# Size and zero padding of the SBUF row buffer that feeds the three-tap short convolution

A Trainium2 kernel in Tile, reviewed for correctness before it was run.

## The reference

~~~python
import jax, jax.numpy as jnp
from jax import lax
import numpy as np
D_MODEL = 1024
BATCH = 1
SEQ = 1024
DEPTH = 1
DEC_BATCH = 1
DEC_SEQ = 256
PAST_LEN = 128
N_MIXERS = 2
CONV_WIDTH = 3
MLSTM_HEADS = 8
QK_DIM = D_MODEL // (2 * MLSTM_HEADS)
V_DIM = D_MODEL // MLSTM_HEADS
QK_W = MLSTM_HEADS * QK_DIM
MLSTM_PROJ = 2 * QK_W + 2 * D_MODEL + 4 * MLSTM_HEADS
CHUNK = 128
D_FF = -(-8 * D_MODEL // (3 * 256)) * 256
EPS = 1e-6
kernel_name = "hybrid_conv_mlstm_bidir_encoder"
def rms_norm(x, g):
    xf = x.astype(jnp.float32)
    y = xf * lax.rsqrt(jnp.mean(xf * xf, axis=-1, keepdims=True) + EPS)
    return (y * g.astype(jnp.float32)).astype(x.dtype)
def short_conv_mixer(x, w_in, conv_w, w_out):
    S = x.shape[1]
    b, c, v = jnp.split(x @ w_in, 3, axis=-1)
    u = c * v
    pad = CONV_WIDTH // 2
    up = jnp.pad(u, ((0, 0), (pad, pad), (0, 0)))
    conv = sum(up[:, j:j + S] * conv_w[j] for j in range(CONV_WIDTH))
    return (b * conv) @ w_out
def mlstm_chunkwise(q, k, v, log_i, log_f):
    Bn, H, S, dk = q.shape
    dv = v.shape[-1]
    nc = S // CHUNK
    def to_chunks(a):
        return jnp.moveaxis(a.reshape((Bn, H, nc, CHUNK) + a.shape[3:]), 2, 0)
    xs = tuple(map(to_chunks, (q, k, v, log_i, log_f)))
    lower = jnp.tril(jnp.ones((CHUNK, CHUNK), dtype=bool))
    def step(carry, xs_c):
        C, n, m = carry
        qb, kb, vb, ib, fb = xs_c
        bcum = jnp.cumsum(fb, axis=-1)
        dmat = bcum[..., :, None] - bcum[..., None, :] + ib[..., None, :]
        dmat = jnp.where(lower, dmat, -jnp.inf)
        m_inter = bcum + m[..., None]
        m_t = jnp.maximum(m_inter, jnp.max(dmat, axis=-1))
        w_intra = jnp.exp(dmat - m_t[..., None])
        w_inter = jnp.exp(m_inter - m_t)
        scores = jnp.einsum('bhtd,bhsd->bhts', qb, kb) * w_intra
        num = (jnp.einsum('bhts,bhsv->bhtv', scores, vb)
               + w_inter[..., None] * jnp.einsum('bhtd,bhdv->bhtv', qb, C))
        den = jnp.sum(scores, axis=-1) + w_inter * jnp.einsum('bhtd,bhd->bht', qb, n)
        h = num / jnp.maximum(jnp.abs(den), jnp.exp(-m_t))[..., None]
        b_last = bcum[..., -1]
        d_last = b_last[..., None] - bcum + ib
        m_new = jnp.maximum(b_last + m, jnp.max(d_last, axis=-1))
        w_s = jnp.exp(d_last - m_new[..., None])
        decay = jnp.exp(b_last + m - m_new)
        C_new = decay[..., None, None] * C + jnp.einsum('bhs,bhsd,bhsv->bhdv', w_s, kb, vb)
        n_new = decay[..., None] * n + jnp.einsum('bhs,bhsd->bhd', w_s, kb)
        return (C_new, n_new, m_new), h
    init = (jnp.zeros((Bn, H, dk, dv), jnp.float32),
            jnp.zeros((Bn, H, dk), jnp.float32),
            jnp.zeros((Bn, H), jnp.float32))
    _, hs = lax.scan(step, init, xs)
    return jnp.moveaxis(hs, 0, 2).reshape(Bn, H, S, dv)
def mlstm_mixer(x, w_in, b_gate, norm_g, w_out):
    Bn, S, _ = x.shape
    H = MLSTM_HEADS
    proj = x @ w_in
    q, k, v, o, gates = jnp.split(
        proj, [QK_W, 2 * QK_W, 2 * QK_W + D_MODEL, 2 * QK_W + 2 * D_MODEL], axis=-1)
    def heads(a, d):
        return a.reshape(Bn, S, H, d).transpose(0, 2, 1, 3).astype(jnp.float32)
    qh = heads(q, QK_DIM) * (QK_DIM ** -0.5)
    kh = heads(k, QK_DIM)
    vh = heads(v, V_DIM)
    g = (gates.astype(jnp.float32) + b_gate.astype(jnp.float32)).transpose(0, 2, 1)
    i_f, f_f, i_b, f_b = jnp.split(g, 4, axis=1)
    h_fwd = mlstm_chunkwise(qh, kh, vh, i_f, jax.nn.log_sigmoid(f_f))
    flip = lambda a: jnp.flip(a, axis=2)
    h_bwd = flip(mlstm_chunkwise(flip(qh), flip(kh), flip(vh), flip(i_b),
                                 flip(jax.nn.log_sigmoid(f_b))))
    h = h_fwd + h_bwd
    h = h * lax.rsqrt(jnp.mean(h * h, axis=-1, keepdims=True) + EPS)
    h = h.transpose(0, 2, 1, 3).reshape(Bn, S, D_MODEL) * norm_g.astype(jnp.float32)
    h = (jax.nn.sigmoid(o.astype(jnp.float32)) * h).astype(x.dtype)
    return h @ w_out
def swiglu(x, w_in, w_out):
    gate, up = jnp.split(x @ w_in, 2, axis=-1)
    return (jax.nn.silu(gate) * up) @ w_out
def trunk(x, norms, conv_w_in, conv_w, conv_w_out,
          mlstm_w_in, mlstm_b_gate, mlstm_norm, mlstm_w_out, ffn_w_in, ffn_w_out):
    for i in range(DEPTH):
        j = i // N_MIXERS
        h = rms_norm(x, norms[i, 0])
        if i % N_MIXERS == 0:
            mix = short_conv_mixer(h, conv_w_in[j], conv_w[j], conv_w_out[j])
        else:
            mix = mlstm_mixer(h, mlstm_w_in[j], mlstm_b_gate[j], mlstm_norm[j], mlstm_w_out[j])
        x = x + rms_norm(mix, norms[i, 1])
        h = rms_norm(x, norms[i, 2])
        x = x + rms_norm(swiglu(h, ffn_w_in[i], ffn_w_out[i]), norms[i, 3])
    return x
def setup_inputs(seed: int = 0) -> dict:
    key = jax.random.key(seed)
    ks = jax.random.split(key, 16)
    n_conv = (DEPTH + N_MIXERS - 1) // N_MIXERS
    n_ml = DEPTH // N_MIXERS
    H = MLSTM_HEADS
    nrm = lambda k, s, scale: jax.random.normal(k, s, jnp.float32) * scale
    gb = jax.random.normal(ks[7], (n_ml, 4 * H), jnp.float32)
    gate_offset = jnp.concatenate([jnp.zeros((H,)), 3.0 * jnp.ones((H,)),
                                   jnp.zeros((H,)), 3.0 * jnp.ones((H,))]).astype(jnp.float32)
    return {
        "x_prompt": nrm(ks[0], (BATCH, SEQ, D_MODEL), 1.0),
        "x_sample": nrm(ks[1], (DEC_BATCH, DEC_SEQ, D_MODEL), 1.0),
        "norms": 1.0 + nrm(ks[2], (DEPTH, 4, D_MODEL), 0.05),
        "conv_w_in": nrm(ks[3], (n_conv, D_MODEL, 3 * D_MODEL), D_MODEL ** -0.5),
        "conv_w": nrm(ks[4], (n_conv, CONV_WIDTH, D_MODEL), CONV_WIDTH ** -0.5),
        "conv_w_out": nrm(ks[5], (n_conv, D_MODEL, D_MODEL), D_MODEL ** -0.5),
        "mlstm_w_in": nrm(ks[6], (n_ml, D_MODEL, MLSTM_PROJ), D_MODEL ** -0.5),
        "mlstm_b_gate": gate_offset + 0.3 * gb,
        "mlstm_norm": 1.0 + nrm(ks[8], (n_ml, D_MODEL), 0.05),
        "mlstm_w_out": nrm(ks[9], (n_ml, D_MODEL, D_MODEL), D_MODEL ** -0.5),
        "ffn_w_in": nrm(ks[10], (DEPTH, D_MODEL, 2 * D_FF), D_MODEL ** -0.5),
        "ffn_w_out": nrm(ks[11], (DEPTH, D_FF, D_MODEL), D_FF ** -0.5),
    }
def reference(x_prompt, x_sample, norms, conv_w_in, conv_w, conv_w_out,
              mlstm_w_in, mlstm_b_gate, mlstm_norm, mlstm_w_out, ffn_w_in, ffn_w_out):
    y_prompt = trunk(x_prompt, norms, conv_w_in, conv_w, conv_w_out,
                     mlstm_w_in, mlstm_b_gate, mlstm_norm, mlstm_w_out, ffn_w_in, ffn_w_out)
    y_sample = trunk(x_sample, norms, conv_w_in, conv_w, conv_w_out,
                     mlstm_w_in, mlstm_b_gate, mlstm_norm, mlstm_w_out, ffn_w_in, ffn_w_out)
    return (y_prompt, y_sample)
_drawn_inputs = setup_inputs
def setup_inputs(seed=0):
    import zlib
    import numpy as np
    out = dict(_drawn_inputs(seed))
    spreads = {}
    factors = {}
    for name, (base, spread) in spreads.items():
        noise = np.random.default_rng([zlib.crc32(name.encode()), seed]).standard_normal(out[name].shape)
        drawn = base * np.exp(spread * noise) if base else spread * noise
        out[name] = __import__('jax').numpy.asarray(drawn.astype(out[name].dtype))
    for name, factor in factors.items():
        out[name] = (out[name] * factor).astype(out[name].dtype)
    return out
~~~

## The kernel before

This version passed the check below.

~~~python
from contextlib import ExitStack
import concourse.bass as bass
import concourse.tile as tile
from concourse import mybir
from concourse._compat import with_exitstack
from concourse.masks import make_identity
F32 = mybir.dt.float32
F32R = mybir.dt.float32r
BF16 = mybir.dt.bfloat16
AF = mybir.ActivationFunctionType
ALU = mybir.AluOpType
P = 128
D = 1024
KD = D // P
KH = KD // 2
H = D // 2
SEQ_P, SEQ_S = 1024, 256
T = SEQ_P + SEQ_S
NT = T // P
F = 2816
KF = F // P
KP = KF // 2
EPS = 1e-6
CH = [(0, 512), (512, 512), (1024, 256)]
UNITS = [(0, 4), (1, 5), (2, 6), (3, 7), (8, 9)]
HALF = len(UNITS) * P
GROUPS = [[0]] + [[j, j + 1] for j in range(1, KP, 2)]
SLOTS = 23
@with_exitstack
def encoder_kernel(ctx: ExitStack, tc: tile.TileContext, xT, x, g0T, gB, cwT, w1, w2, w3, w4, out_p, out_s):
    nc = tc.nc
    PS = bass.MemoryType.PSUM
    const = ctx.enter_context(tc.tile_pool(name="const", bufs=1))
    tmp = ctx.enter_context(tc.tile_pool(name="tmp", bufs=3))
    mem = ctx.enter_context(tc.tile_pool(name="mem", bufs=1))
    ps = ctx.enter_context(tc.tile_pool(name="ps", bufs=8, space=PS))
    dram = ctx.enter_context(tc.tile_pool(name="dram", bufs=1, space=bass.MemoryType.DRAM))
    free = {
        "b": [f"b{i}" for i in range(SLOTS)],
        "a": [f"a{i}" for i in range(3)],
        "s": [f"s{i}" for i in range(2)],
    }
    held = {}
    def get(name, shape, dt=F32, kind="b"):
        if kind == "as":
            kind = "s" if free["s"] else "a"
        tag = free[kind].pop(0)
        t = mem.tile([P, *shape], dt, tag=tag, name=name)
        held[id(t)] = (t, tag)
        return t
    def put(*tiles):
        for t in tiles:
            tag = held.pop(id(t))[1]
            free[tag[0]].append(tag)
    nhalf = const.tile([P, 4], F32, tag="nhalf", name="nhalf")
    nc.vector.memset(nhalf, -0.5)
    g0 = const.tile([P, KD], F32, tag="g0", name="g0")
    nc.scalar.dma_start(g0, g0T)
    warm = const.tile([P, 4], F32, tag="warm", name="warm")
    nc.scalar.activation(warm, nhalf, AF.Copy)
    cw = const.tile([P, 3, KD], F32, tag="cw", name="cw")
    ident = const.tile([P, P], F32, tag="ident", name="ident")
    make_identity(nc, ident)
    x1d = dram.tile([NT, P, D], F32, tag="x1d", name="x1d")
    actd = dram.tile([len(UNITS), KP, P, 14 * P], F32, tag="actd", name="actd")
    def f32(ap):
        return ap.bitcast(F32)
    def split(hi, lo, src):
        nc.scalar.activation(hi, src, AF.Copy)
        nc.vector.tensor_tensor(out=lo, in0=src, in1=f32(hi), op=ALU.subtract)
    def sub(out, a, b):
        nc.vector.tensor_tensor(out=out, in0=a, in1=b, op=ALU.subtract)
    def add(out, a, b):
        return nc.vector.tensor_tensor(out=out, in0=a, in1=b, op=ALU.add)
    def mul(out, a, b):
        nc.vector.tensor_tensor(out=out, in0=a, in1=b, op=ALU.mult)
    def copy(out, a):
        nc.scalar.activation(out, a, AF.Copy)
    def new_ps(name):
        return ps.tile([P, 512], F32, tag="mm", name=name)
    def new_tmp(name):
        return tmp.tile([P, 512], F32, tag="ta", name=name, bufs=6)
    def rstd(dst, sums, n, pin=lambda ins: ins):
        pin(nc.vector.tensor_scalar(out=dst, in0=sums, scalar1=1.0 / D, scalar2=EPS, op0=ALU.mult, op1=ALU.add))
        nc.gpsimd.tensor_tensor(out=dst, in0=dst, in1=nhalf[:, :n], op=ALU.pow)
    def small(n, name, dt=F32):
        return tmp.tile([P, 4], dt, tag="small", name=name, bufs=8)[:, :n]
    def sumsq(parts, name, pin=lambda ins: ins):
        acc = small(2, name)
        for h, src in enumerate(parts):
            junk = new_tmp(f"j_{name}_{h}")
            nc.scalar.activation(junk, src, AF.Square, accum_out=acc[:, h : h + 1])
        tot = small(1, name + "t")
        pin(nc.vector.tensor_tensor(out=tot, in0=acc[:, 0:1], in1=acc[:, 1:2], op=ALU.add))
        rstd(tot, tot, 1, pin)
        return tot
    def halves(ap):
        return [ap[:, :H], ap[:, H:]]
    class Feat:
        def __init__(self, name, dt=F32, kinds=None):
            self.t = {(kh, c): get(f"{name}{kh}{c}", [KH, 512], dt) for kh in (0, 1) for c in (0, 1)}
            self.t[2] = get(f"{name}2", [KD, 256], dt)
        def ap(self, c, k):
            return self.t[2][:, k] if c == 2 else self.t[k // KH, c][:, k % KH]
        def tiles(self, i):
            if i >= 8:
                return [(0, KD, self.t[2][:, :, (i - 8) * P : (i - 7) * P])]
            t0 = i % 4 * P
            return [(kh * KH, KH, self.t[kh, i // 4][:, :, t0 : t0 + P]) for kh in (0, 1)]
        def put(self):
            put(*self.t.values())
    TERMS = ((0, 0), (0, 1), (1, 0))
    xf = Feat("x")
    hf = [Feat("hh", F32R), Feat("hl", F32R)]
    ones = const.tile([P, P], F32R, tag="ones", name="ones")
    nc.scalar.activation(ones, ident, AF.Copy, scale=0.0, bias=1.0)
    UW = T + 4
    u = get("u", [UW], kind="a")
    for col in (0, SEQ_P + 1, SEQ_P + 2, UW - 1):
        nc.vector.memset(u[:, col : col + 1], 0.0)
    r1 = get("r1", [T], kind="a")
    r2 = get("r2", [T], kind="a")
    def u_off(t):
        return 1 + t if t < SEQ_P else 3 + t
    idle = new_tmp("idle")
    nc.vector.memset(idle, 0.0)
    warmup = new_ps("warmup")
    for j in range(2):
        nc.tensor.matmul(warmup, idle[:, :P], idle, start=j == 0, stop=j == 1)
    def load_x(c, k0, k1):
        t0, n = CH[c]
        src = xT[k0:k1, :, t0 : t0 + n].rearrange("k p t -> p k t")
        dst = xf.t[2] if c == 2 else xf.t[k0 // KH, c]
        nc.sync.dma_start(dst if c == 2 else dst[:, k0 % KH : (k1 - 1) % KH + 1], src)
    stage = [get(f"stage{i}", [KH, 3 * P]) for i in (0, 1)]
    wd = w1.rearrange("(s d) p (k c) -> d k p s c", s=3, k=KD)
    for k in range(KD):
        load_x(0, k, k + 1)
        nc.sync.dma_start(stage[k // KH][:, k % KH].rearrange("p (s c) -> p s c", s=3), wd[0, k])
    nc.sync.dma_start(cw, cwT)
    def split_x(c, ks=range(KD)):
        for k in ks:
            s = g0[:, k : k + 1]
            nc.scalar.activation(hf[0].ap(c, k), xf.ap(c, k), AF.Copy, scale=s)
            nc.vector.scalar_tensor_tensor(
                out=hf[1].ap(c, k), in0=xf.ap(c, k), scalar=s, in1=f32(hf[0].ap(c, k)),
                op0=ALU.mult, op1=ALU.subtract,
            )
    rx = {}
    def sumsq_x(c):
        n = CH[c][1]
        rx[c] = small(n // P, f"rx{c}")
        for i2 in range(n // P // 2):
            rows = get(f"rows{c}_{i2}", [2, D])
            for h in range(2):
                i = 2 * i2 + h
                nc.sync.dma_start(rows[:, h], x[CH[c][0] // P + i])
                nc.scalar.activation(rows[:, h], rows[:, h], AF.Square, accum_out=rx[c][:, i : i + 1])
            put(rows)
    def stats(c):
        t0, n = CH[c]
        rstd(rx[c], rx[c], n // P)
        r = [small(n // P, f"r{p}{c}", F32R) for p in "hl"]
        split(*r, rx[c])
        bc = new_ps(f"bc{c}")
        dg = get(f"dg{c}", [2, n], F32R)
        for j in range(2):
            for i in range(n // P):
                nc.vector.tensor_scalar(
                    out=dg[:, j, i * P : (i + 1) * P], in0=ident, scalar1=f32(r[j][:, i : i + 1]),
                    scalar2=None, op0=ALU.mult,
                )
            nc.tensor.matmul(bc[:, :n], ones, dg[:, j], start=j == 0, stop=j == 1)
        put(dg)
        copy(r1[:, t0 : t0 + n], bc[:, :n])
        nc.scalar.activation(r2[:, t0 : t0 + n], bc[:, :n], AF.Square)
    pt, tb, cs = {}, {}, {}
    wt, raw = {}, {}
    ORDER = [("w1", s * KD + d) for d in range(KD) for s in (1, 2, 0)] + [("w2", k) for k in range(KD)]
    N1 = 3 * KD
    srcs = {"w1": w1, "w2": w2}
    def load_w(n):
        if n < len(ORDER) and n not in raw and n not in wt:
            kind, a = ORDER[n]
            raw[n] = get(f"{kind}r{n}", [D], kind="s")
            nc.sync.dma_start(raw[n], srcs[kind][a])
    def ensure_w(n):
        if n < len(ORDER) and n not in wt:
            load_w(n)
            wt[n] = get(f"{ORDER[n][0]}s{n}", [2, D], F32R)
            split(wt[n][:, 0], wt[n][:, 1], raw[n])
            put(raw.pop(n))
            load_w(n + 1)
    def mm1(n, chunks):
        s, d = (1, 2, 0)[n % 3], n // 3
        for c in chunks:
            pt[s, c] = new_ps(f"p{s}{d}_{c}")
        for k in range(KD):
            sl = slice(k * P, (k + 1) * P)
            for j, (w, part) in enumerate(TERMS):
                for c in chunks:
                    nc.tensor.matmul(
                        pt[s, c][:, : CH[c][1]], wt[n][:, w, sl], hf[part].ap(c, k),
                        start=k == 0 and j == 0, stop=k == KD - 1 and j == 2,
                    )
    def evac_c(d, c):
        t0, n = CH[c]
        cs[c] = new_tmp(f"cs{d}_{c}")
        mul(cs[c][:, :n], pt[1, c][:, :n], r2[:, t0 : t0 + n])
    def evac_v(d, c):
        t0, n = CH[c]
        uo = u_off(t0)
        mul(u[:, uo : uo + n], cs[c][:, :n], pt[2, c][:, :n])
    def conv(d, c):
        t0, n = CH[c]
        uo = u_off(t0) - 1
        tb[c] = new_tmp(f"tb{d}_{c}")
        t = tb[c][:, :n]
        nc.scalar.activation(t, u[:, uo : uo + n], AF.Copy, scale=cw[:, 0, d : d + 1])
        for j in (1, 2):
            nc.vector.scalar_tensor_tensor(
                out=t, in0=u[:, uo + j : uo + j + n], scalar=cw[:, j, d : d + 1], in1=t,
                op0=ALU.mult, op1=ALU.add,
            )
        mul(t, t, r1[:, t0 : t0 + n])
    def evac_b(d, c):
        n = CH[c][1]
        mul(zf.ap(c, d), tb[c][:, :n], pt[0, c][:, :n])
    for s in (1, 2, 0):
        pt[s, 0] = new_ps(f"p{s}0_0")
    for i in range(3):
        wt[i] = get(f"w1s{i}", [2, D], F32R)
    for k in range(KD):
        split_x(0, [k])
        for i in range(3):
            sl = slice(k * P, (k + 1) * P)
            src = (1, 2, 0)[i] * P
            split(wt[i][:, 0, sl], wt[i][:, 1, sl], stage[k // KH][:, k % KH, src : src + P])
        for i, s in enumerate((1, 2, 0)):
            sl = slice(k * P, (k + 1) * P)
            for j, (w, part) in enumerate(TERMS):
                nc.tensor.matmul(
                    pt[s, 0], wt[i][:, w, sl], hf[part].ap(0, k),
                    start=k == 0 and j == 0, stop=k == KD - 1 and j == 2,
                )
    put(*stage)
    load_x(1, 0, 4)
    load_x(1, 4, 8)
    split_x(1)
    sumsq_x(0)
    load_x(2, 0, 8)
    mm1(0, [1])
    split_x(2)
    xf.put()
    zf = Feat("z")
    mm1(1, [1])
    stats(0)
    evac_c(0, 0)
    evac_v(0, 0)
    sumsq_x(1)
    mm1(2, [1])
    sumsq_x(2)
    mm1(0, [2])
    mm1(1, [2])
    stats(1)
    evac_c(0, 1)
    evac_v(0, 1)
    conv(0, 0)
    evac_b(0, 0)
    put(wt.pop(0), wt.pop(1))
    ensure_w(3)
    mm1(2, [2])
    put(wt.pop(2))
    stats(2)
    evac_c(0, 2)
    evac_v(0, 2)
    ensure_w(4)
    for c in (1, 2):
        conv(0, c)
        evac_b(0, c)
    for n in range(3, N1):
        s, d = (1, 2, 0)[n % 3], n // 3
        ensure_w(n + 2)
        mm1(n, range(3))
        put(wt.pop(n))
        for c in range(3):
            {1: evac_c, 2: evac_v, 0: evac_b}[s](d, c)
        if s == 2:
            for c in range(3):
                conv(d, c)
    put(u, r1, r2)
    hf[0].put()
    hf[1].put()
    for k in range(KD):
        ensure_w(N1 + k)
    w2t = [wt.pop(N1 + k) for k in range(KD)]
    gb = get("gb", [2, D])
    for i in (0, 1):
        nc.sync.dma_start(gb[:, i], gB[i].partition_broadcast(P))
    ar = {(kh, c): get(f"ar{kh}{c}", [KH, 512]) for kh in (0, 1) for c in (0, 1)}
    hs = [get(f"hs{p}", [KD, 256], F32R) for p in "hl"]
    hts, mx, zs = {}, {}, {}
    def transposes(i):
        for q in range(2):
            o = new_ps(f"tr{i}_{q}")
            for k in range(4):
                nc.tensor.transpose(
                    o[:, k * P : (k + 1) * P], hts[i][:, (4 * q + k) * P : (4 * q + k + 1) * P], ident
                )
            ov = o.rearrange("p (k t) -> p k t", k=4)
            if i < 8:
                t0 = i % 4 * P
                dst = ar[q, i // 4][:, :, t0 : t0 + P]
                if q:
                    nc.vector.tensor_copy(dst, ov)
                else:
                    copy(dst, ov)
            else:
                t0 = (i - 8) * P
                split(*(h[:, 4 * q : 4 * q + 4, t0 : t0 + P] for h in hs), ov)
        put(hts.pop(i))
    def split_z(i):
        zs[i] = get(f"zs{i}", [2, KD, P], F32R)
        for k0, n, src in zf.tiles(i):
            split(zs[i][:, 0, k0 : k0 + n], zs[i][:, 1, k0 : k0 + n], src)
    def mm2(*tiles, ks=range(KD)):
        for i in tiles:
            if i not in mx:
                mx[i] = [new_ps(f"mx{i}_{h}") for h in range(2)]
        for k in ks:
            for i in tiles:
                for j, (w, part) in enumerate(TERMS):
                    for h in range(2):
                        nc.tensor.matmul(
                            mx[i][h], zs[i][:, part, k], w2t[k][:, w, h * H : (h + 1) * H],
                            start=k == 0 and j == 0, stop=k == KD - 1 and j == 2,
                        )
    def after_mm2(i):
        put(zs.pop(i))
        xt = xts.pop(i)
        o = mx.pop(i)
        r = sumsq(o, f"n1_{i}")
        x1 = get(f"x1_{i}", [D], kind="a")
        for h in range(2):
            sl = slice(h * H, (h + 1) * H)
            nc.vector.scalar_tensor_tensor(
                out=x1[:, sl], in0=o[h], scalar=r, in1=gb[:, 0, sl], op0=ALU.mult, op1=ALU.mult
            )
        add(x1, x1, xt)
        put(xt)
        nc.sync.dma_start(x1d[i], x1)
        r = sumsq(halves(x1), f"n2_{i}")
        hts[i] = get(f"ht{i}", [D], kind="s")
        nc.vector.scalar_tensor_tensor(out=hts[i], in0=x1, scalar=r, in1=gb[:, 1], op0=ALU.mult, op1=ALU.mult)
        put(x1)
    ORDER2 = [i for uu in UNITS for i in uu]
    xts = {}
    def load_xt(i):
        xts[i] = get(f"xt{i}", [D], kind="a")
        nc.sync.dma_start(xts[i], x[i])
    raw3, t3 = {}, {}
    def load_w3(f):
        if f < KF:
            raw3[f] = get(f"w3r{f}", [4, 512])
            nc.sync.dma_start(raw3[f][:, 0:4:3], w3[f].rearrange("p (b c) -> p b c", b=2))
            nc.sync.dma_start(raw3[f][:, 1:3], w3[KF + f].rearrange("p (b c) -> p b c", b=2))
    def sums(rw, part=(0, 1)):
        if 0 in part:
            sub(rw[:, 0], rw[:, 1], rw[:, 0])
            sub(rw[:, 1], rw[:, 2], rw[:, 1])
        if 1 in part:
            sub(rw[:, 2], rw[:, 2], rw[:, 0])
            sub(rw[:, 3], rw[:, 3], rw[:, 2])
    def make(f, what):
        if f >= KF:
            return
        if what == "sums":
            sums(raw3[f])
            return
        blocks = {"g": slice(0, 4, 3), "u": slice(1, 3), "t13": slice(0, 2), "t24": slice(2, 4)}[what]
        t = t3[what, f] = get(f"w3{what}{f}", [2, 2, 512], F32R)
        split(t[:, 0], t[:, 1], raw3[f][:, blocks])
        sums_made[f] = sums_made.get(f, 0) + what.startswith("t")
        if sums_made[f] == 2:
            put(raw3.pop(f))
    sums_made = {}
    cb = {}
    def make_c(name, src):
        cb[name] = [get(f"{name}{p}", [KH, 512], F32R) for p in "hl"]
        for k in (0, 2):
            split(cb[name][0][:, k : k + 2], cb[name][1][:, k : k + 2], src[:, k : k + 2])
    def product(out, stat, mov, first, last, n=512):
        for k in range(KH):
            for j, (w, part) in enumerate(TERMS):
                nc.tensor.matmul(
                    out[:, :n], stat(w, k), mov(part, k),
                    start=first and k == 0 and j == 0, stop=last and k == KH - 1 and j == 2,
                    skip_group_check=not first and n == 512,
                )
    load_xt(ORDER2[0])
    load_xt(ORDER2[1])
    split_z(ORDER2[0])
    split_z(ORDER2[1])
    for n, i in enumerate(ORDER2):
        last = n == NT - 1
        if n == 0:
            mm2(i, ORDER2[1])
        elif n > 1:
            mm2(i, ks=range(KH))
            if last:
                put(*w2t[:KH])
            transposes(ORDER2[n - 2])
            mm2(i, ks=range(KH, KD))
        if last:
            put(*w2t[KH:])
        after_mm2(i)
        if n and not last:
            split_z(ORDER2[n + 1])
            load_xt(ORDER2[n + 1])
        if n == 6:
            put(*(zf.t[kh, c] for kh in (0, 1) for c in (0, 1)))
            load_w3(0)
            for what in ("g", "u", "sums"):
                make(0, what)
        if n == 8:
            put(zf.t[2])
            make_c("a11", ar[0, 0])
    a11, a12, a21, a22 = ar[0, 0], ar[1, 0], ar[0, 1], ar[1, 1]
    make_c("a12", a12)
    add(a21, a21, a22)
    sub(a11, a21, a11)
    make(0, "t24")
    make_c("s2", a11)
    s3 = get("s3", [KH, 512])
    nc.gpsimd.tensor_tensor(out=s3, in0=a22, in1=a11, op=ALU.subtract)
    make(0, "t13")
    make_c("s1", a21)
    put(a21)
    make_c("s3", s3)
    put(s3)
    nc.gpsimd.tensor_tensor(out=a12, in0=a12, in1=a11, op=ALU.subtract)
    put(a11)
    A11, A12, S1, S2, S3, S4, A22 = range(7)
    act = {}
    act_left = set(range(KP))
    def spill(j):
        a, b = act.pop(2 * j), act.pop(2 * j + 1)
        a11, a21, a12, a22 = a[:, 0], a[:, 1], b[:, 0], b[:, 1]
        def part(c, src):
            st = get(f"st{j}_{c}", [2, HALF], F32R, kind="as" if j == KP - 1 else "s")
            split(st[:, 0], st[:, 1], src)
            for p in range(2):
                nc.sync.dma_start(
                    actd[:, j, :, (2 * c + p) * P : (2 * c + p + 1) * P].rearrange("u p t -> p u t"),
                    f32(st[:, p]).rearrange("p (u t) -> p u t", t=P),
                )
            put(st)
        part(A11, a11)
        yield
        part(A12, a12)
        yield
        part(A22, a22)
        yield
        add(a21, a21, a22)
        yield
        part(S1, a21)
        yield
        sub(a11, a21, a11)
        yield
        part(S2, a11)
        yield
        sub(a22, a22, a11)
        yield
        part(S3, a22)
        yield
        sub(a12, a12, a11)
        yield
        part(S4, a12)
        put(a, b)
        act_left.discard(j)
    def ffn_in(f):
        def W(what, b):
            return lambda w, k: t3[what, f][:, w, b, k * P : (k + 1) * P]
        def C(name):
            return lambda part, k: cb[name][part][:, k]
        def S(k0):
            return lambda part, k: hs[part][:, k0 + k]
        def done(what, *names):
            if what:
                put(t3.pop((what, f)))
            if final:
                for name in names:
                    put(*cb.pop(name))
                while not {0, 1} <= set(made) and step():
                    pass
        late, final = f == 0, f == KF - 1
        X, Y, Z = (new_ps(f"{q}{f}") for q in "xyz")
        SG, SU = (new_ps(f"{q}{f}") for q in ("sg", "su"))
        c11, c12, c22, g2 = (new_tmp(f"{q}{f}") for q in ("c11_", "c12_", "c22_", "g2_"))
        a = get(f"act{f}", [2, HALF], kind="a")
        act[f] = a
        product(X, W("g", 0), C("a11"), True, True)
        copy(c11, X)
        if not late:
            product(SG, W("g", 0), S(0), True, False, 256)
        done(None, "a11")
        product(Y, W("g", 1), C("a12"), True, True)
        add(c11, c11, Y)
        nc.scalar.activation(c11, c11, AF.Silu)
        if not late:
            product(SG, W("g", 1), S(KH), False, True, 256)
            done("g", "a12")
            make(f + 1, "g")
        load_w3(f + 2 if f else 1)
        if f:
            make(f + 1, "u")
            make(f + 1, "sums")
        product(X, W("t24", 0), C("s2"), False, True)
        done(None, "s2")
        copy(c12, X)
        if late:
            make_c("a22", ar[1, 1])
            put(ar[1, 1])
            make_c("s4", ar[1, 0])
            put(ar[1, 0])
            make(1, "g")
        product(Z, W("t13", 0), C("s1"), True, True)
        product(X, W("t13", 1), C("s3"), False, True)
        copy(c22, X)
        add(c22, c22, Z)
        done("t13", "s1", "s3")
        if f:
            make(f + 1, "t13")
            product(SU, W("u", 0), S(0), True, False, 256)
        else:
            transposes(ORDER2[-2])
            transposes(ORDER2[-1])
            put(gb)
            make(1, "u")
            make(1, "sums")
        product(X, W("t24", 1), C("a22"), False, True)
        done("t24", "a22")
        nc.scalar.activation(g2, X, AF.Silu)
        mul(a[:, 1, :512], g2, c22)
        if f:
            make(f + 1, "t24")
            product(SU, W("u", 1), S(KH), False, True, 256)
        else:
            make(1, "t13")
        product(Z, W("u", 1), C("s4"), False, True)
        add(c12, c12, Z)
        mul(a[:, 0, :512], c11, c12)
        if late:
            for o, what in ((SG, "g"), (SU, "u")):
                for b in (0, 1):
                    product(o, W(what, b), S(b * KH), b == 0, b == 1, 256)
            done("g")
            make(1, "t24")
            load_w3(2)
        done("u", "s4")
        gs = new_tmp(f"gs{f}")
        nc.scalar.activation(gs[:, :256], SG[:, :256], AF.Silu)
        mul(
            a[:, :, 512:HALF],
            gs[:, :256].rearrange("p (h t) -> p h t", h=2),
            SU[:, :256].rearrange("p (h t) -> p h t", h=2),
        )
        if f % 2 and not final:
            for _ in spill(f // 2):
                pass
    t4, raw4 = {}, {}
    def pieces():
        return len(free["a"]) + len(free["s"]) - bool(act_left)
    def load_w4():
        j = len(raw4)
        if j < KP and pieces() >= 2:
            raw4[j] = [get(f"w4r{j}{h}", [2, 512], kind="as") for h in (0, 1)]
            nc.sync.dma_start(raw4[j][0], w4[2 * j].rearrange("p (b c) -> p b c", b=2))
            for b in (0, 1):
                nc.sync.dma_start(raw4[j][1][:, b], w4[2 * j + 1][:, (1 - b) * H : (2 - b) * H])
    def w4_steps():
        for gi, grp in enumerate(GROUPS):
            yield 1, grp[0]
            b11 = get(f"w4b11_{gi}", [len(grp), 2, 512], F32R)
            for jn, j in enumerate(grp):
                (ra, rb), t = raw4[j], {"b11": b11[:, jn]}
                copy(t["b11"][:, 0], ra[:, 0])
                sub(t["b11"][:, 1], ra[:, 0], f32(t["b11"][:, 0]))
                def block(what, src):
                    t[what] = get(f"w4{what}_{j}", [2, 2, 512], F32R)
                    copy(t[what][:, 0], src)
                def low(what, src):
                    sub(t[what][:, 1], src, f32(t[what][:, 0]))
                yield 1, j
                block("b22", rb)
                low("b22", rb)
                yield 0, j
                sub(ra[:, 0], ra[:, 1], ra[:, 0])
                sub(ra[:, 1], rb[:, 0], ra[:, 1])
                yield 1, j
                block("t13", ra)
                sub(rb[:, 0], rb[:, 0], ra[:, 0])
                sub(rb[:, 1], rb[:, 1], rb[:, 0])
                yield 1, j
                block("t24", rb)
                low("t13", ra)
                yield 0, j
                low("t24", rb)
                put(ra, rb)
                made[j] = t
                yield 0, grp[min(jn + 1, len(grp) - 1)]
            t4[gi] = b11
    made = {}
    w4_gen = w4_steps()
    w4_next = [next(w4_gen)]
    STREAM = [(gi, ui) for gi in range(len(GROUPS)) for ui in range(len(UNITS))]
    ut = {}
    asked = [0]
    def load_units(upto):
        while asked[0] < min(upto, len(STREAM)) and len(free["b"]) >= len(GROUPS[STREAM[asked[0]][0]]):
            n = asked[0]
            gi, ui = STREAM[n]
            grp = GROUPS[gi]
            for j in grp:
                t = ut[n, j] = get(f"ut{ui}_{j}", [6, 2, P], F32R)
                nc.sync.dma_start(f32(t), actd[ui, j][:, : 12 * P].rearrange("p (c h t) -> p c h t", c=6, h=2))
            t = ut[n] = tmp.tile([P, 2, 2, P], F32R, tag="ta", name=f"ut{ui}_{gi}l", bufs=6)
            nc.sync.dma_start(
                f32(t[:, : len(grp)]),
                actd[ui, grp[0] : grp[-1] + 1, :, 12 * P :].rearrange("j p (h t) -> p j h t", h=2),
            )
            asked[0] += 1
    def step(keep=0):
        load_w4()
        if not w4_next[0]:
            return False
        places, j = w4_next[0]
        if j not in raw4 or places and len(free["b"]) < places + keep:
            return False
        w4_next[0] = next(w4_gen, None)
        return True
    ys = {}
    def unit_products(n):
        gi, ui = STREAM[n]
        grp = GROUPS[gi]
        first, last = gi == 0, gi == len(GROUPS) - 1
        end = n == len(STREAM) - 1
        i0, i1 = UNITS[ui]
        bank = {}
        def run(q, c, what, b, start, dst, cols, copies):
            if start:
                bank[q] = new_ps(f"{q}o{gi}_{ui}")
            for jn, j in enumerate(grp):
                w = made[j][what]
                for m, (wp, ap) in enumerate(TERMS):
                    nc.tensor.matmul(
                        bank[q], ut[n][:, jn, ap] if c == A22 else ut[n, j][:, c, ap],
                        w[:, wp] if what == "b11" else w[:, wp, b],
                        start=start and jn == 0 and m == 0, stop=jn == len(grp) - 1 and m == 2,
                        skip_group_check=not start,
                    )
            y = ys[dst][:, cols * H : (cols + 1) * H]
            if first and copies:
                copy(y, bank[q])
            else:
                add(y, y, bank[q])
        def free_t(what):
            if ui == len(UNITS) - 1:
                if what == "b11":
                    put(t4[gi])
                else:
                    put(*(made[j][what] for j in grp))
        yield run("x", A11, "b11", 0, True, i0, 0, True)
        free_t("b11")
        yield run("z", S1, "t13", 0, True, i1, 1, True)
        yield run("x", S2, "t24", 0, False, i0, 1, True)
        yield run("z", S4, "b22", 0, False, i0, 1, False)
        if end:
            run("x", S3, "t13", 1, False, i1, 1, False)
            finish_right(i0)
            finish_right(i1)
        yield run("y", A12, "b22", 1, True, i0, 0, False)
        free_t("b22")
        if not end:
            run("x", S3, "t13", 1, False, i1, 1, False)
        free_t("t13")
        for j in grp:
            put(ut.pop((n, j)))
        yield
        if end:
            finish_left(i0)
        run("x", A22, "t24", 1, False, i1, 0, True)
        free_t("t24")
        if end:
            finish_left(i1)
            for i, h in ((i0, 0), (i1, 0), (i1, 1), (i0, 1)):
                scale(i, h)
        elif last:
            for i in UNITS[ui]:
                finishing.append(finish(i))
    tail = {}
    finishing = []
    def squares(acc, i, hs_):
        for h in hs_:
            junk = get(f"j_n3_{i}_{h}", [512], kind="as")
            nc.scalar.activation(junk, halves(ys[i])[h], AF.Square, accum_out=acc[:, h : h + 1])
            put(junk)
    def out_row(i):
        return out_p[i] if i < 8 else out_s[i - 8]
    def finish(i):
        acc, r = small(2, f"n3_{i}"), small(1, f"n3_{i}t")
        squares(acc, i, (0, 1))
        add(r, acc[:, 0:1], acc[:, 1:2])
        rstd(r, r, 1)
        yield
        y = ys[i]
        nc.vector.scalar_tensor_tensor(out=y, in0=y, scalar=r, in1=tail["g3"], op0=ALU.mult, op1=ALU.mult)
        nc.gpsimd.tensor_tensor(out=y, in0=y, in1=tail[i], op=ALU.add)
        nc.sync.dma_start(out_row(i), y)
    def scale_g(i, h):
        mul(halves(tail["yg", i])[h], halves(ys[i])[h], halves(tail["g3"])[h])
    def finish_right(i):
        tail["acc", i], tail["r", i] = small(2, f"n3e{i}"), small(1, f"n3r{i}")
        tail["part", i] = small(1, f"n3p{i}")
        tail["yg", i] = get(f"yg{i}", [D], kind="as")
        squares(tail["acc", i], i, (1,))
        nc.vector.tensor_scalar(
            out=tail["part", i], in0=tail["acc", i][:, 1:2], scalar1=1.0 / D, scalar2=EPS, op0=ALU.mult, op1=ALU.add
        )
        scale_g(i, 1)
    def finish_left(i):
        r = tail["r", i]
        squares(tail["acc", i], i, (0,))
        scale_g(i, 0)
        nc.vector.tensor_scalar(
            out=r, in0=tail["acc", i][:, 0:1], scalar1=1.0 / D, scalar2=tail["part", i],
            op0=ALU.mult, op1=ALU.add,
        )
        nc.gpsimd.tensor_tensor(out=r, in0=r, in1=nhalf[:, :1], op=ALU.pow)
    def scale(i, h):
        y = halves(ys[i])[h]
        nc.vector.scalar_tensor_tensor(
            out=y, in0=halves(tail["yg", i])[h], scalar=tail["r", i], in1=halves(tail[i])[h],
            op0=ALU.mult, op1=ALU.add,
        )
        (nc.sync, nc.scalar)[h].dma_start(halves(out_row(i))[h], y)
    def load_x1(ui):
        if "g3" not in tail:
            tail["g3"] = get("g3", [D], kind="as")
            nc.sync.dma_start(tail["g3"], gB[2].partition_broadcast(P))
        t = get(f"x1l{ui}", [2, D])
        for h, i in enumerate(UNITS[ui]):
            tail[i] = t[:, h]
            nc.sync.dma_start(tail[i], x1d[i])
    for f in range(KF):
        ffn_in(f)
    for ui, (i0, i1) in enumerate(UNITS):
        yt = get(f"y{ui}", [2, D])
        ys[i0], ys[i1] = yt[:, 0], yt[:, 1]
    rest = spill(KP - 1)
    def extra():
        if finishing and next(finishing[0], True):
            finishing.pop(0)
    before = None
    with tc.manual_schedule():
        load_units(1)
        for n, (gi, ui) in enumerate(STREAM):
            load_units(n + 1)
            while not set(made).issuperset(GROUPS[gi]):
                if not step():
                    if next(rest, True):
                        raise RuntimeError("no place for the weights")
            if gi == len(GROUPS) - 1:
                load_x1(ui)
            cur = unit_products(n)
            for slot in range(6):
                if slot == 2 and before:
                    for _ in before:
                        pass
                    load_units(n + 2)
                next(cur)
                load_units(n + 2)
                extra()
                keep = len(GROUPS[min(gi + 1, len(GROUPS) - 1)]) if asked[0] < n + 2 else 0
                if gi == 0 or slot % 2:
                    step(keep)
                else:
                    next(rest, None)
            before = cur
        for _ in before:
            pass
        while finishing:
            extra()
def kernel(
    x_prompt, x_sample, norms, conv_w_in, conv_w, conv_w_out,
    mlstm_w_in, mlstm_b_gate, mlstm_norm, mlstm_w_out, ffn_w_in, ffn_w_out,
):
    import numpy as np
    import concourse.bacc as bacc
    from concourse.bass_utils import run_bass_kernel_spmd
    a = np.ascontiguousarray
    def tiled(w, nm):
        return a(np.asarray(w).reshape(KD, P, nm, P).transpose(2, 1, 0, 3).reshape(nm, P, D))
    x = np.concatenate([np.asarray(x_prompt)[0], np.asarray(x_sample)[0]], axis=0)
    nr = np.asarray(norms)[0]
    ins = {
        "xT": a(x.T.reshape(KD, P, T)),
        "x": a(x.reshape(NT, P, D)),
        "g0T": a(nr[0].reshape(KD, P).T),
        "gB": a(nr[1:4]),
        "cwT": a(np.asarray(conv_w)[0].reshape(3, KD, P).transpose(2, 0, 1)),
        "w1": tiled(conv_w_in[0], 3 * KD),
        "w2": a(np.asarray(conv_w_out)[0].reshape(KD, P, D)),
        "w3": tiled(ffn_w_in[0], 2 * KF),
        "w4": a(np.asarray(ffn_w_out)[0].reshape(KF, P, D)),
    }
    outs = {"out_p": (SEQ_P // P, P, D), "out_s": (SEQ_S // P, P, D)}
    nc = bacc.Bacc("TRN2", target_bir_lowering=False, num_devices=1, dynamic_dma_scratch_size=1024)
    args = [nc.dram_tensor(k, v.shape, F32, kind="ExternalInput").ap() for k, v in ins.items()]
    args += [nc.dram_tensor(k, s, F32, kind="ExternalOutput").ap() for k, s in outs.items()]
    with tile.TileContext(nc) as tc:
        encoder_kernel(tc, *args)
    r = run_bass_kernel_spmd(nc, [ins], core_ids=[0])
    got = r.results[0]
    return (
        got["out_p"].reshape(1, SEQ_P, D),
        got["out_s"].reshape(1, SEQ_S, D),
    )
~~~

## The change

The row buffer `u` holds the gated product for both sequences, with zero columns around each so that the three-tap convolution can read its neighbours without edge cases. The change allocates the row with a rounder width, `T + 16` floats, which is 5184 bytes. The closing zero column keeps its place directly after the second sequence and is now named by its own index, `T + 3`, instead of through the end of the row.

~~~diff
--- before.py
+++ after.py
@@ -113,11 +113,11 @@
     xf = Feat("x")
     hf = [Feat("hh", F32R), Feat("hl", F32R)]
     ones = const.tile([P, P], F32R, tag="ones", name="ones")
     nc.scalar.activation(ones, ident, AF.Copy, scale=0.0, bias=1.0)
-    UW = T + 4
+    UW = T + 16
     u = get("u", [UW], kind="a")
-    for col in (0, SEQ_P + 1, SEQ_P + 2, UW - 1):
+    for col in (0, SEQ_P + 1, SEQ_P + 2, T + 3):
         nc.vector.memset(u[:, col : col + 1], 0.0)
     r1 = get("r1", [T], kind="a")
     r2 = get("r2", [T], kind="a")
     def u_off(t):
~~~

## The check

The check is the build for the chip, then a run in the instruction-level simulator with its race detector on. The run must end, and the outputs must be finite and agree with the reference within bounds. The ways it can end:

A. it passes
B. a data race: two accesses to the same memory (SBUF, PSUM or DRAM) that nothing orders, a PSUM bank conflict among them
C. a semaphore race: a wait that different increments can meet, or an increment or clear that is not ordered with a wait and can change what the wait sees
D. deadlock or hang: instructions wait on each other for ever, whether the build finds the cycle, the simulator stops, or the run times out
E. NaN or inf turns up in an output or on the way
F. wrong values: finite, but they differ from the reference by more than the check allows
G. a read of memory that was never written or still holds another tile's data, or an access out of bounds
H. the build refuses the kernel: no space, an operand or instruction that the hardware rules do not allow, or a check of the builder such as low-precision accumulation
I. the chip stops the program with an error

## The review, before the run

The change touches one allocation and one index. The risks are an unwritten column that gets read, a moved halo, and SBUF space.

**Zero columns.** Before, `UW - 1` was `T + 4 - 1 = 1283`. Now the list names `T + 3 = 1283`. The four memset columns are therefore still 0, 1025, 1026 and 1283.

**Writes to `u`.** `evac_v` writes `u[:, uo : uo + n]` with `uo = u_off(t0)`.
- Chunk 0 writes columns 1 to 512.
- Chunk 1 writes columns 513 to 1024.
- Chunk 2 has `u_off(1024) = 1027` and writes columns 1027 to 1282.
- With the memsets, columns 0 to 1283 are all covered.

**Reads of `u`.** `conv` starts at `u_off(t0) - 1` and reads `n` columns at offsets 0, 1 and 2.
- Chunk 0 reads columns 0 to 513.
- Chunk 1 reads 512 to 1025 and ends on a zero.
- Chunk 2 reads 1026 to 1283, starting and ending on a zero.
- The new columns 1284 to 1295 are never written, and nothing reads them. No instruction takes the whole of `u`, so the simulator's NaN fill there cannot reach a result.

**Order between writers and readers.** Chunk 0's read of column 513 needs chunk 1's `evac_v`. The code still issues `evac_v(0, 1)` before `conv(0, 0)`. In the steady loop, all three `evac_v` calls come before the three `conv` calls. Tile tracks these accesses, and the ranges are the same as before. The next trip's writes wait on the previous trip's reads as they did.

**Slot reuse.** `u` takes tag `a0`, the first in `free["a"]`. `put(u, r1, r2)` returns it after the last `conv`. Later users of the `a` tags are `x1_`, `xt`, `act`, `w4r`, `st` and the tail tiles. They need at most 1280 floats, and each has its own shape. The wider slot changes neither the number of tags nor the order of `get` and `put`, so no slot deadlock can appear. `pieces()` counts tags, not bytes.

**SBUF space.** This deserves the least trust, because the kernel is packed tight. Per partition, with slots padded to 32 bytes:
- `const`: 32 + 32 + 32 + 96 + 512 + 512 = 1216.
- `tmp`: 6 × 2048 + 8 × 32 = 12544.
- `b` tags: 23 × 8192 = 188416.
- `s` tags: 2 × 5120 = 10240, set by `st` with `[2, HALF]`.
- `a` tags before: 5152 + 5120 + 5120 = 15392, since 5136 rounds to 5152.
- `a` tags after: 5184 + 5120 + 5120 = 15424.

The total goes from 227808 to 227840, which is 32 bytes more. The Trainium skill, page "SBUF — State Buffer", gives 224 KiB active per partition, or 229376 bytes, less the DMA-descriptor scratch. The kernel sets `dynamic_dma_scratch_size=1024`, which leaves 228352 if that is the whole carveout. About 512 bytes remain, enough for a few small builder constants. The build would refuse the kernel only if unseen reservations used almost exactly the previous 544-byte margin.

**Addresses and alignment.** Tiles placed after `a0` may shift by 32 bytes. Every operand stays 4-byte aligned, and start partitions are unchanged. No transposing DMA is present.

**PSUM, semaphores and scheduling.** No instruction, operand extent, engine or bank changes. The instruction stream and its waits should be as in the passing version, including the `tc.manual_schedule()` part.

**Numerics.** The same products, taps and halo zeros are used, so the results should be the same.

Chances: A 95%, B 0.5%, C 0.3%, D 0.5%, E 0.4%, F 0.5%, G 0.6%, H 2%, I 0.2%.
Forecast: A

## The result

The version passed the check. It also gave the right result on a Trainium2 chip.

## An earlier try

An earlier version of this change read memory that it had not written, or went out of bounds:

~~~text
RuntimeError: Attempt to read data for sbuf tensor u_100 (id: 27) accessed memory that's partially uninitialized
~~~

From that version to this one:

~~~diff
--- before.py
+++ after.py
@@ -116,7 +116,7 @@
     nc.scalar.activation(ones, ident, AF.Copy, scale=0.0, bias=1.0)
     UW = T + 16
     u = get("u", [UW], kind="a")
-    for col in (0, SEQ_P + 1, SEQ_P + 2, UW - 1):
+    for col in (0, SEQ_P + 1, SEQ_P + 2, T + 3):
         nc.vector.memset(u[:, col : col + 1], 0.0)
     r1 = get("r1", [T], kind="a")
     r2 = get("r2", [T], kind="a")
~~~

## Why

The change is safe because the four zeroed columns are the same four as before, and no instruction reaches the twelve new ones.

**The closing zero column.** The row is allocated with `UW = T + 16`, which is 1296 floats, and the last zeroed column is `T + 3 = 1283`. In the version before the change, `UW - 1` was also 1283. The layout has one zero before the first sequence and two between the sequences, so the second sequence fills columns 1027 to 1282. Its closing zero belongs at 1283, whatever the row's width.

**Who reads it.** `conv` sets `uo = u_off(t0) - 1`. For chunk 2, `u_off(1024)` is 1027, so `uo` is 1026 and `n` is 256.
- The activation reads `u[:, uo : uo + n]`, columns 1026 to 1281.
- The trip `j = 1` reads columns 1027 to 1282.
- The trip `j = 2` reads columns 1028 to 1283.

Only `j = 2` touches 1283, and it does so for every `d`. `evac_v` never writes that column, so one memset before the loops serves all trips.

**The slip that breaks it.** The earlier try had the wider row but kept `UW - 1`, which is then 1295. The memset zeroed a column nobody reads, and 1283 was never written. The run ended with "Attempt to read data for sbuf tensor u_100 (id: 27) accessed memory that's partially uninitialized". "Partially" fits the count: of the 256 columns read at `j = 2`, only the last was unwritten. By that count the first such read is the `j = 2` step of `conv(0, 2)`, in `for c in (1, 2):`; the message names no instruction. The difference between the two tries is that one index, so the pair of runs decides the cause.

**The new columns.** Columns 1284 to 1295 stay unwritten in the passing version. This is harmless because every access to `u` is a slice, and none ends past 1283.

**Order of writers and readers.** Chunk 0 reads up to column 513, which belongs to chunk 1. In the prologue `evac_v(0, 1)` stands before `conv(0, 0)`, and `evac_v(0, 2)` before the `conv` calls for chunks 1 and 2. In the steady loop `s == 2` first finishes `evac_v` for all three chunks and then runs `conv`. Tile orders these overlapping accesses, and the change moves none of them.

**Space.** The row grows from 5136 to 5184 bytes per partition. The tag `a0` takes its size from its largest tile, which is `u`; the other users of the `a` tags need at most 5120 bytes. The number of tags and the order of `get` and `put` are the same, so no new wait for a slot arises. The build accepted the kernel, so the wider slot fits.

**What is not settled.** The passing run does not show how much SBUF is left. The margin of about 512 bytes is arithmetic on the code and assumes that the scratch setting is the whole reservation. What the earlier try would have produced on a chip was not run. No speed was shown for either width.

## On a chip

The passing version was also run on a Trainium2 chip and gave the right result, so for that run nothing about correctness stays open. A chip run of the earlier try is not shown, and nothing shown says whether a chip would report the read of column 1283 or simply use whatever bytes were there.

## The review in hindsight

The forecast was right. The deciding step was the pair of counts: "The four memset columns are therefore still 0, 1025, 1026 and 1283", and "Chunk 2 reads 1026 to 1283, starting and ending on a zero". The first shows that the zeros did not move with the wider row; the second shows that 1283 is the column that must hold one. The remark that no instruction takes the whole of `u` closed the remaining question about the unwritten tail.

The review gave SBUF space the least trust and the 2% on H. That was reasonable for this version, since the columns could be settled by counting while the builder's reservations could not be read from the code. The earlier try, which the review had not seen, shows that the place where this change was easy to get wrong is the closing zero column, which belongs to letter G. The review listed "an unwritten column that gets read" first among the risks and closed it with numbers.

## What to carry to other kernels

When a padded row is widened, search for every index derived from its width, such as `UW - 1`, and ask whether it means the end of the allocation or the end of the data. Compute the columns that each tap of a stencil reads, last chunk included, and check that each one is written. A read that reaches unwritten padding takes in bytes that the kernel never defined, so list the slices that read the row and look for any that runs past the written columns, one that takes the whole tile included.
